# A change to a kernel

A Trainium2 kernel in raw Bass. Each change is traced through the code before it is run; then its result is given, and at the end why.

## The inputs

From the reference program:

~~~python
D_MODEL = 1024
BATCH = 1
SEQ = 1024
DEPTH = 1
DEC_BATCH = 1
DEC_SEQ = 512
PAST_LEN = 128
ATTN_WIDTH = D_MODEL // 2
CONV_WIDTH = D_MODEL - ATTN_WIDTH
HEAD_DIM = 64
N_HEADS = ATTN_WIDTH // HEAD_DIM
N_KV_HEADS = 2
KV_GROUP = N_HEADS // N_KV_HEADS
KV_WIDTH = N_KV_HEADS * HEAD_DIM
IN_WIDTH = ATTN_WIDTH + 2 * KV_WIDTH + 2 * CONV_WIDTH
CONV_K = 31
GRID_W = 64
ROPE_THETA = 10000.0
AXIS_DIM = HEAD_DIM // 2
Q_BLOCK = 128
N_EXPERTS = 16
EXPERT_FF = 2 * D_MODEL
CAPACITY_FACTOR = 2
EPS = 1e-6
kernel_name = "hymba_attn_conformer_ec_moe_encoder"
_drawn_inputs = setup_inputs
def setup_inputs(seed: int = 0) -> dict:
    key = jax.random.key(seed)
    ks = jax.random.split(key, 20)
    f32 = jnp.float32
    def nrm(k, shape, scale):
        return jax.random.normal(k, shape, f32) * scale
    def gain(k, shape):
        return 1.0 + 0.02 * jax.random.normal(k, shape, f32)
    return {
        "x_prompt": nrm(ks[0], (BATCH, SEQ, D_MODEL), 1.0),
        "x_sample": nrm(ks[1], (DEC_BATCH, DEC_SEQ, D_MODEL), 1.0),
        "attn_norm_g": gain(ks[2], (DEPTH, D_MODEL)),
        "w_in": nrm(ks[3], (DEPTH, D_MODEL, IN_WIDTH), D_MODEL ** -0.5),
        "q_norm_g": gain(ks[4], (DEPTH, HEAD_DIM)),
        "k_norm_g": gain(ks[5], (DEPTH, HEAD_DIM)),
        "conv_dw_w": nrm(ks[6], (DEPTH, CONV_K, CONV_WIDTH), CONV_K ** -0.5),
        "conv_dw_b": nrm(ks[7], (DEPTH, CONV_WIDTH), 0.02),
        "conv_ln_g": gain(ks[8], (DEPTH, CONV_WIDTH)),
        "conv_ln_b": nrm(ks[9], (DEPTH, CONV_WIDTH), 0.02),
        "attn_out_g": gain(ks[10], (DEPTH, ATTN_WIDTH)),
        "conv_out_g": gain(ks[11], (DEPTH, CONV_WIDTH)),
        "w_out": nrm(ks[12], (DEPTH, D_MODEL, D_MODEL), D_MODEL ** -0.5),
        "ffn_norm_g": gain(ks[13], (DEPTH, D_MODEL)),
        "w_router": nrm(ks[14], (DEPTH, D_MODEL, N_EXPERTS), D_MODEL ** -0.5),
        "w_gate": nrm(ks[15], (DEPTH, N_EXPERTS, D_MODEL, EXPERT_FF), D_MODEL ** -0.5),
        "w_up": nrm(ks[16], (DEPTH, N_EXPERTS, D_MODEL, EXPERT_FF), D_MODEL ** -0.5),
        "w_down": nrm(ks[17], (DEPTH, N_EXPERTS, EXPERT_FF, D_MODEL), EXPERT_FF ** -0.5),
    }
def setup_inputs(seed=0):
    import zlib
    import numpy as np
    out = dict(_drawn_inputs(seed))
    spreads = {}
    factors = {'q_norm_g': 4.269,
     'k_norm_g': 3.853,
     'conv_ln_g': 4.043,
     'conv_ln_b': 4.695,
     'attn_out_g': 4.389,
     'conv_out_g': 4.23,
     'ffn_norm_g': 4.272}
    for name, (base, spread) in spreads.items():
        noise = np.random.default_rng([zlib.crc32(name.encode()), seed]).standard_normal(out[name].shape)
        drawn = base * np.exp(spread * noise) if base else spread * noise
        out[name] = __import__('jax').numpy.asarray(drawn.astype(out[name].dtype))
    for name, factor in factors.items():
        out[name] = (out[name] * factor).astype(out[name].dtype)
    return out
~~~

## The kernel

This version passes the check below. Parts that the changes do not touch are left out, as marked.

~~~python
from contextlib import ExitStack
import concourse.bass as bass
from concourse import mybir
import numpy as np
F32 = mybir.dt.float32
F32R = mybir.dt.float32r
U32 = mybir.dt.uint32
ALU = mybir.AluOpType
ACT = mybir.ActivationFunctionType
AX_X = mybir.AxisListType.X
P = 128
D = 1024
KD = D // P
N_PROMPT, N_SAMPLE = 1024, 512
TILES = (N_PROMPT + N_SAMPLE) // P
HD = 64
NH, NKV = 8, 2
AW = NH * HD
CW = D - AW
NC_CONV = CW // P
CONV_K = 31
PAD = CONV_K // 2
ROT_TILES = N_PROMPT // P
EPS = 1e-6
NE = 16
CAP_P, CAP_S = 2 * N_PROMPT // NE, 2 * N_SAMPLE // NE
CAP = CAP_P + CAP_S
GROUPS = [(0, N_PROMPT // P, N_PROMPT, 0), (N_PROMPT // P, N_SAMPLE // P, N_SAMPLE, N_PROMPT + 2 * PAD)]
SLOT = N_PROMPT + N_SAMPLE + 4 * PAD
CHUNKS = 7
CCOLS = 256
HALF = N_PROMPT // 2
SEL_ROWS = 3 * NE
SAMPLE_ROW = 2 * NE
COL_NORM, COL_TAP, COL_BIAS = 0, KD, KD + NC_CONV * CONV_K
COLS = COL_BIAS + NC_CONV
ROW_Q, ROW_K, ROW_LNG, ROW_LNB, ROW_MIX, ROW_FFN = 0, 2 * HD, 4 * HD, 4 * HD + CW, 4 * HD + 2 * CW, 4 * HD + 2 * CW + D
ROWS = ROW_FFN + D
EC = 24
CH = 2048
RAW_SLOTS, SPLIT_SLOTS = 4, 3
PAIRS = 8
UNDER_CONV_TOK = (NC_CONV + 1) * SLOT + 2 * TILES * NKV * HD
WO_SLOTS = 7
EARLY = 2
CV, C_STD, C_RSTD, M_SSQ, M_MS, M_STD, M_RSTD = 0, 1, 2, 3, 5, 7, 9
TURN = 8
def encoder_layer_kernel(nc, x_prompt, x_sample, w_in, w_out, w_router, w_gate, w_up, w_down,
                         cols, rows, rotary, ident_in, y_prompt, y_sample):
    h_rows = nc.dram_tensor("h_rows", [N_PROMPT + N_SAMPLE, D], F32).ap()
# ... lines 51 to 56 left out
    def x_rows(t):
        src, i = (x_prompt, t) if t < ROT_TILES else (x_sample, t - ROT_TILES)
        return src[0, i * P:(i + 1) * P, :]
    def y_rows(t):
        dst, i = (y_prompt, t) if t < ROT_TILES else (y_sample, t - ROT_TILES)
        return dst[0, i * P:(i + 1) * P, :]
    with ExitStack() as ctx:
        def sem(name):
            return ctx.enter_context(nc.semaphore(name))
        def in_region(stack, name, shape, dt):
            return stack.enter_context(nc.sbuf_tensor(name, shape, dt))
        psum = ctx.enter_context(nc.psum_tensor("psum", [P, 8, 512], F32))
        ident2 = in_region(ctx, "ident2", [P, 2 * P], F32)
        ident, reversal = ident2[:, 0:P], ident2[:, P:2 * P]
        colp = in_region(ctx, "colp", [P, COLS], F32)
        tok = in_region(ctx, "tok", [P, TILES, AW], F32)
        stat = in_region(ctx, "stat", [P, TILES, 16], F32)
# ... lines 74 to 88 left out
        with ExitStack() as region:
# ... lines 90 to 109 left out
            with ExitStack() as rb:
# ... lines 111 to 162 left out
        consts_in = sem("consts_in"); tables_in = sem("tables_in")
        pads_zero = sem("pads_zero"); rot_ready = sem("rot_ready")
# ... lines 165 to 168 left out
        wi_h = sem("wi_h"); wi_l = sem("wi_l")
        pr_glu = sem("pr_glu"); glu_sig = sem("glu_sig"); glu_u = sem("glu_u")
        pr_tok = sem("pr_tok"); t_sq = sem("t_sq"); t_ssq = sem("t_ssq"); t_var = sem("t_var"); t_std = sem("t_std")
        t_rstd = sem("t_rstd"); t_norm = sem("t_norm"); rope_a = sem("rope_a"); rope_b = sem("rope_b"); rope_c = sem("rope_c")
        v_ok = sem("v_ok"); conv_tap = sem("conv_tap"); pool_tap = sem("pool_tap"); pool_mul = sem("pool_mul")
# ... lines 174 to 195 left out
        GLU_BLOCKS = [(g, c, b) for g in range(2) for c in range(NC_CONV) for b in range(GROUPS[g][2] // 512)]
        glu_no = {key: n for n, key in enumerate(GLU_BLOCKS)}
        glu_by = [sum(k[0] < g for k in GLU_BLOCKS) for g in range(3)]
        TOK_STEPS = [(g, c, t) for g in range(2) for c in range(3) for t in range(GROUPS[g][0], GROUPS[g][0] + GROUPS[g][1])]
        tok_no = {key: n for n, key in enumerate(TOK_STEPS)}
        tok_by = [sum(k[0] < g for k in TOK_STEPS) for g in range(3)]
        UNITS = [(g, h, t) for g in range(2) for h in range(NH) for t in range(GROUPS[g][0], GROUPS[g][0] + GROUPS[g][1])]
        HALVES = [GROUPS[g][2] // 512 for g, _, _ in UNITS]
        half_no = [sum(HALVES[:n]) for n in range(len(UNITS) + 1)]
        TAPS = [(0, c, k) for c in range(NC_CONV) for k in range(CONV_K)] + [(1, c, k) for c in (1, 2, 3) for k in range(CONV_K)]
        POOL_TAPS = [(1, 0, k) for k in range(CONV_K)]
        def conv_operands(g, c, k):
            T, base = GROUPS[g][2], GROUPS[g][3]
            return (conv[:, c, base + PAD:base + PAD + T], conv[:, c + 1, base + k:base + k + T],
                    colp[:, COL_TAP + c * CONV_K + k:COL_TAP + c * CONV_K + k + 1])
        NU = len(UNITS)
        PROMPT_UNITS = NH * GROUPS[0][1]
        NORM_UNIT = NU - 6
        def conv_tile_at(u):
            i = u - PROMPT_UNITS
            return i // 2 if i >= 0 and i % 2 == 0 and i // 2 < TILES else None
        def square_tile_at(u):
            i = u - PROMPT_UNITS - 4
            return i if 0 <= i < ROT_TILES else None
        def glu_bank(n):
            return 4 + 2 * (n % 2)
        def tok_bank(n):
            return 4 + n % 4
        def sample_tiles_at(g, c, t):
            ahead = ROT_TILES + t - 2 if (g, c) == (0, 2) and 2 <= t < 2 + TILES - ROT_TILES else None
            now = ROT_TILES + t - 3 if (g, c) == (0, 2) and 3 <= t < 3 + TILES - ROT_TILES else None
            return ahead, now
        def x_transposed(t):
            return psum[:, 2 * (t % 2):2 * (t % 2) + 2, :].rearrange("p a (k b) -> p (a k) b", k=4)
        def flat(banks):
            return banks.rearrange("p a b -> p (a b)")
        def wi_multiplied(eng, n):
            g, c = n // CHUNKS, n % CHUNKS
            if c < NC_CONV:
                eng.wait_ge(pr_glu, glu_no[g, c, GROUPS[g][2] // 512 - 1] + 1)
            else:
                eng.wait_ge(pr_tok, tok_no[g, c - NC_CONV, GROUPS[g][0] + GROUPS[g][1] - 1] + 1)
        def y_stored(eng):
            for i in range(2):
                eng.wait_ge(y_out[i], 16 * TILES // 2)
                eng.wait_ge(h_out[i], 16 * TILES // 2)
        def k_twice(t):
            return k_tok[:, t, :].rearrange("p (h d) -> p h d", h=NKV).unsqueeze(2).broadcast_to([P, NKV, 2, HD])
        block = ctx.enter_context(nc.Block())
        @block.sync
        def _(sp):
            def load_x(t):
                if t >= 2:
                    sp.wait_ge(xT, t - 1)
                sp.dma_start(xin[:, t % 2, :], x_rows(t)).then_inc(x_in[t % 2], 16)
            def load_wi(g, c):
                n = CHUNKS * g + c
                for hf in range(2):
                    ks = slice(hf * KD // 2, (hf + 1) * KD // 2)
                    if n >= 1:
                        sp.wait_ge(wi_l, 2 * (n - 1) + hf + 1)
                    if c < NC_CONV:
                        c0, c1 = AW + 2 * NKV * HD + c * P, AW + 2 * NKV * HD + CW + c * P
                    else:
                        c0 = (c - NC_CONV) * CCOLS
                        c1 = c0 + P
                    sp.dma_start(wi_raw[:, hf, :, 0:P], wi[:, ks, c0:c0 + P]).then_inc(wi_in[hf], 16)
                    sp.dma_start(wi_raw[:, hf, :, P:CCOLS], wi[:, ks, c1:c1 + P]).then_inc(wi_in[hf], 16)
            load_x(0)
            sp.dma_start(ident2[:, :], ident_in).then_inc(consts_in, 16)
            load_x(1)
            sp.dma_start(colp[:, :], cols).then_inc(consts_in, 16)
            load_wi(0, 0)
            load_x(2)
            load_x(3)
            sp.dma_start(rot_src, rotary).then_inc(tables_in, 16)
            sp.dma_start(rope_gain, rows[0, 0:4 * HD].partition_broadcast(P)).then_inc(tables_in, 16)
            for i, r0 in enumerate((ROW_LNG, ROW_LNB)):
                sp.dma_start(lngb[:, i, :], rows[0, r0:r0 + CW].partition_broadcast(P)).then_inc(lngb_in, 16)
            for t in range(4, ROT_TILES):
                load_x(t)
# ... lines 277 to 342 left out
                def by_head(table):
                    return table[:, x, r, :].unsqueeze(1).broadcast_to([P, heads, HD])
# ... lines 345 to 401 left out
        def _(act):
            def square_x(t):
                act.wait_ge(x_in[t % 2], 16 * (t // 2 + 1))
                i = t if t < ROT_TILES else t - ROT_TILES
                act.activation(hT_lo[:, :, i * P:(i + 1) * P], xin[:, t % 2, :].rearrange("p (k b) -> p k b", k=KD),
                               ACT.Square, accum_out=stat[:, t, 0:1]).then_inc(x_sq, 1)
                act.wait_ge(x_var, t + 1)
                act.activation(stat[:, t, 2:3], stat[:, t, 1:2], ACT.Sqrt).then_inc(x_std, 1)
            def split_x(g, t):
                i = t - GROUPS[g][0]
                act.wait_ge(xT, t + 1)
                act.copy(hT_hi[:, :, i * P:(i + 1) * P], x_transposed(t)).then_inc(hT_h, 1)
            def split_wi(g, c):
                n = CHUNKS * g + c
                if n == 0:
                    act.wait_ge(consts_in, 32)
                if n >= 2:
                    wi_multiplied(act, n - 2)
                for hf in range(2):
                    act.wait_ge(wi_in[hf], 32 * (n + 1))
                    for k in range(KD // 2):
                        kk = hf * KD // 2 + k
                        last = act.activation(wi_hi[:, n % 2, kk, :], wi_raw[:, hf, k, :], ACT.Copy,
                                              scale=colp[:, COL_NORM + kk:COL_NORM + kk + 1])
                    last.then_inc(wi_h, 1)
            for g in range(2):
# ... lines 428 to 436 left out
                for c in range(NC_CONV):
                    split_wi(g, c + 1)
                    for b in range(GROUPS[g][2] // 512):
                        n = glu_no[g, c, b]
                        act.wait_ge(pr_glu, n + 1)
                        if n >= 1:
                            act.wait_ge(glu_u, n)
                        act.activation(sig_a[:, :], psum[:, glu_bank(n) + 1, :], ACT.Sigmoid).then_inc(glu_sig, 1)
                for c in range(3):
                    if c + 1 < 3:
                        split_wi(g, NC_CONV + c + 1)
                    for t in range(t0, t0 + nt):
                        if (g, c) == (0, 2) and t == nt - 1:
                            split_wi(1, 0)
                        n = tok_no[g, c, t]
                        bank = tok_bank(n)
                        w = CCOLS if c < 2 else NKV * HD
                        act.wait_ge(pr_tok, n + 1)
                        if n >= 1:
                            act.wait_ge(t_ssq, n)
                        act.activation(sq[:, 0:w], psum[:, bank, 0:w], ACT.Square).then_inc(t_sq, 1)
                        if c == 2:
                            act.copy(val[:, t, :], psum[:, bank, w:CCOLS]).then_inc(v_ok, 1)
                        act.wait_ge(t_var, n + 1)
                        act.activation(hstat[:, n % 2, 1, 0:w // HD], hstat[:, n % 2, 0, 0:w // HD], ACT.Sqrt).then_inc(t_std, 1)
                        ahead, now = sample_tiles_at(g, c, t)
                        if ahead is not None:
                            square_x(ahead)
                        if now is not None:
                            split_x(1, now)
            wi_multiplied(act, 2 * CHUNKS - 1)
            def split_high(t):
                act.wait_ge(rope_c, tok_by[1] if t < ROT_TILES else tok_no[1, 2, t] + 1)
                if t >= 2:
                    act.wait_ge(qk_T, t - 1)
                act.copy(q_split[:, t % 2, :, 0:HD].bitcast(F32R), tok[:, t, :].rearrange("p (h d) -> p h d", h=NH)).then_inc(qk_hi, 1)
                act.copy(k_split[:, t % 2, :, 0, :].rearrange("p h (x d) -> p h x d", x=2).bitcast(F32R), k_twice(t)).then_inc(qk_hi, 1)
            split_high(0)
            for t in range(TILES):
# ... lines 476 to 511 left out
            def high_wo(k):
                act.wait_ge(wo_in[k % WO_SLOTS], 16 * (k // WO_SLOTS + 1))
                act.copy(wo_hi[:, k, :], wo_raw[:, k % WO_SLOTS, :]).then_inc(wo_h, 1)
# ... lines 515 to 521 left out
            def out_roots(n, t0, t1):
                act.wait_ge(m_var, n + 1)
                act.activation(cst[:, M_STD:M_STD + 2, t0:t1], cst[:, M_MS:M_MS + 2, t0:t1], ACT.Sqrt).then_inc(m_std, 1)
# ... lines 525 to 575 left out
            def gate_act(e, m):
                act.wait_ge(g_sum, e * PAIRS + (m + 1))
                act.activation(gsum[:, :, :], gsum[:, :, :], ACT.Silu).then_inc(g_act, 1)
            def hid_high(e, m):
                act.wait_ge(h_mul, e * PAIRS + (m + 1))
                act.copy(hid_st[:, 2 * m:2 * m + 2, 0:CAP], hid[:, :, :]).then_inc(h_hi, 1)
            def gathered_high(e):
                act.wait_ge(xg_T, e + 1)
                act.copy(xgT[:, :, 0:CAP].rearrange("p (a b) c -> p a b c", a=4),
                         psum[:, 0:4, 0:2 * CAP].rearrange("p a (b c) -> p a b c", b=2)).then_inc(xg_h, 1)
            def out_low(e):
                act.wait_ge(e_used, e * EC + EC)
                act.wait_ge(o_add, e + 1)
                act.copy(out_lo[:, :], flat(psum[CAP_S:2 * CAP_S, 6:8, :])).then_inc(o_low, 1)
# ... lines 590 to 627 left out
        def _(dve):
            conv_done = [0]
            def conv_run(n):
                for w in range(conv_done[0], min(conv_done[0] + n, len(TAPS))):
                    g, c, k = TAPS[w]
                    out, u, tap = conv_operands(g, c, k)
                    if w:
                        dve.wait_ge(conv_tap, w)
                    if k == 0:
                        dve.wait_ge(glu_u, glu_no[g, c, GROUPS[g][2] // 512 - 1] + 1)
                        if g == 1:
                            dve.wait_ge(pool_tap, len(POOL_TAPS))
                        dve.tensor_scalar(out, u, tap, colp[:, COL_BIAS + c:COL_BIAS + c + 1], ALU.mult, ALU.add
                                          ).then_inc(conv_tap, 1)
                    else:
                        dve.scalar_tensor_tensor(out=out, in0=u, scalar=tap, in1=out, op0=ALU.mult, op1=ALU.add
                                                 ).then_inc(conv_tap, 1)
                    conv_done[0] = w + 1
            def norm_x(t):
                dve.wait_ge(x_sq, t + 1)
                dve.tensor_scalar(stat[:, t, 1:2], stat[:, t, 0:1], 1.0 / D, EPS, ALU.mult, ALU.add).then_inc(x_var, 1)
                dve.wait_ge(x_std, t + 1)
                dve.reciprocal(stat[:, t, 3:4], stat[:, t, 2:3]).then_inc(x_rstd, 1)
                dve.wait_ge(x_rstd, t + 1)
                dve.tensor_scalar(xin[:, t % 2, :], xin[:, t % 2, :], stat[:, t, 3:4], None, ALU.mult).then_inc(x_norm, 1)
            def split_x(g, t):
                i = t - GROUPS[g][0]
                dve.wait_ge(hT_h, t + 1)
                dve.tensor_tensor(hT_lo[:, :, i * P:(i + 1) * P], x_transposed(t),
                                  hT_hi[:, :, i * P:(i + 1) * P].bitcast(F32), ALU.subtract).then_inc(hT_l, 1)
            def split_wi(g, c):
                n = CHUNKS * g + c
                if n == 0:
                    dve.wait_ge(consts_in, 32)
                for hf in range(2):
                    dve.wait_ge(wi_h, 2 * n + hf + 1)
                    for k in range(KD // 2):
                        kk = hf * KD // 2 + k
                        last = dve.scalar_tensor_tensor(
                            out=wi_lo[:, n % 2, kk, :], in0=wi_raw[:, hf, k, :],
                            scalar=colp[:, COL_NORM + kk:COL_NORM + kk + 1],
                            in1=wi_hi[:, n % 2, kk, :].bitcast(F32), op0=ALU.mult, op1=ALU.subtract)
                    last.then_inc(wi_l, 1)
            for g in range(2):
                t0, nt, T, base = GROUPS[g]
# ... lines 673 to 680 left out
                for c in range(NC_CONV):
                    split_wi(g, c + 1)
                    for b in range(T // 512):
                        n = glu_no[g, c, b]
                        dve.wait_ge(glu_sig, n + 1)
                        if n == 0:
                            dve.wait_ge(pads_zero, 1)
                        dve.tensor_tensor(conv[:, c + 1, base + PAD + b * 512:base + PAD + (b + 1) * 512],
                                          psum[:, glu_bank(n), :], sig_a[:, :], ALU.mult).then_inc(glu_u, 1)
                        if c >= 1 or g == 1:
                            conv_run(6 if g == 0 else 4)
                for c in range(3):
                    if c + 1 < 3:
                        split_wi(g, NC_CONV + c + 1)
                    for t in range(t0, t0 + nt):
                        if (g, c) == (0, 2) and t == nt - 1:
                            split_wi(1, 0)
                        n = tok_no[g, c, t]
                        heads = 4 if c < 2 else NKV
                        w = heads * HD
                        hs = hstat[:, n % 2, :, 0:heads]
                        dve.wait_ge(t_sq, n + 1)
                        dve.tensor_reduce(hs[:, 2, :], sq[:, 0:w].rearrange("p (h d) -> p h d", h=heads), AX_X, ALU.add
                                          ).then_inc(t_ssq, 1)
                        dve.wait_ge(t_ssq, n + 1)
                        dve.tensor_scalar(hs[:, 0, :], hs[:, 2, :], 1.0 / HD, EPS, ALU.mult, ALU.add).then_inc(t_var, 1)
                        if (g, c) != (0, 2):
                            conv_run(1)
                        dve.wait_ge(t_std, n + 1)
                        dve.reciprocal(hs[:, 2, :], hs[:, 1, :]).then_inc(t_rstd, 1)
                        dve.wait_ge(t_rstd, n + 1)
                        if n >= 2:
                            dve.wait_ge(rope_c, n - 1)
                        dve.tensor_tensor(qn[:, n % 2, 0:w].rearrange("p (h d) -> p h d", h=heads),
                                          psum[:, tok_bank(n), 0:w].rearrange("p (h d) -> p h d", h=heads),
                                          hs[:, 2, :].unsqueeze(2).broadcast_to([P, heads, HD]), ALU.mult).then_inc(t_norm, 1)
                        ahead, now = sample_tiles_at(g, c, t)
                        if ahead is not None:
                            norm_x(ahead)
                        if now is not None:
                            split_x(1, now)
            def split_low(t):
                dve.wait_ge(qk_hi, 2 * t + 2)
                qs, ks = q_split[:, t % 2, :, :], k_split[:, t % 2, :, :, :]
                dve.tensor_tensor(qs[:, :, HD:2 * HD].bitcast(F32R), tok[:, t, :].rearrange("p (h d) -> p h d", h=NH),
                                  qs[:, :, 0:HD], ALU.subtract).then_inc(qk_lo, 1)
                dve.tensor_tensor(ks[:, :, 1, :].rearrange("p h (x d) -> p h x d", x=2).bitcast(F32R), k_twice(t),
                                  ks[:, :, 0, :].rearrange("p h (x d) -> p h x d", x=2), ALU.subtract).then_inc(qk_lo, 1)
            split_low(0)
            for t in range(TILES):
# ... lines 731 to 733 left out
                dve.tensor_copy(k_st[:, :, :, t * P:(t + 1) * P],
                                psum[:, 2 + 4 * (t % 2), :].rearrange("p (h x b) -> p h x b", h=NKV, x=2)).then_inc(k_st_ok, 1)
            def max_unit(u):
                n = GROUPS[UNITS[u][0]][2]
# ... lines 738 to 761 left out
            def conv_norm(t):
                dve.scalar_tensor_tensor(out=conv_tok[:, t, :], in0=conv_tok[:, t, :], scalar=cst[:, C_RSTD, t:t + 1],
                                         in1=lngb[:, 1, :], op0=ALU.mult, op1=ALU.add).then_inc(c_ln, 1)
# ... lines 765 to 787 left out
            def low_wo(k):
                dve.wait_ge(wo_h, k + 1)
                dve.tensor_tensor(wo_lo[:, k, :], wo_raw[:, k % WO_SLOTS, :], wo_hi[:, k, :].bitcast(F32), ALU.subtract
                                  ).then_inc(wo_l, 1)
# ... lines 792 to 845 left out
            def by_tile(x):
                return lst[:, x, :].unsqueeze(2).broadcast_to([P, TILES, NE])
# ... lines 848 to 892 left out
            def lo_chunk(e, j):
                dve.wait_ge(e_hi, e * EC + (j + 1))
                dve.tensor_tensor(w_lo[:, j % SPLIT_SLOTS, :], raw[:, j % RAW_SLOTS, :],
                                  w_hi[:, j % SPLIT_SLOTS, :].bitcast(F32), ALU.subtract).then_inc(e_lo, 1)
            def gate_sum(e, m):
                dve.wait_ge(g_low, e * PAIRS + (m + 1))
                dve.wait_ge(h_mul, e * PAIRS + m)
                dve.tensor_tensor(gsum[:, :, :], psum[:, 0:2, 0:CAP], low_g[:, :, :], ALU.add).then_inc(g_sum, 1)
# ... lines 901 to 920 left out
            def out_add(e):
                dve.wait_ge(o_low, e + 1)
                dve.wait_ge(put_free, e + 1)
                dve.tensor_tensor(o_s[:, :], flat(psum[0:CAP_S, 6:8, :]), out_lo[:, :], ALU.add).then_inc(o_add, 1)
# ... lines 925 to 957 left out
        def _(pe):
            def product3(out, a_hi, a_lo, b_hi, b_lo, start, stop):
                pe.matmul(out, a_hi, b_hi, start=start, stop=False)
                pe.matmul(out, a_hi, b_lo, start=False, stop=False)
                return pe.matmul(out, a_lo, b_hi, start=False, stop=stop)
            pe.wait_ge(consts_in, 32)
            def x_transposes(t):
                pe.wait_ge(x_norm, t + 1)
                if t >= 2:
                    pe.wait_ge(hT_l, t - 1)
                for k in range(KD):
                    last = pe.transpose(x_transposed(t)[:, k, :], xin[:, t % 2, k * P:(k + 1) * P], ident[:, :])
                last.then_inc(xT, 1)
            for g in range(2):
                t0, nt, T, base = GROUPS[g]
                if g == 0:
                    for t in range(4):
                        x_transposes(t)
                for c in range(NC_CONV):
                    ch = CHUNKS * g + c
                    ws = ch % 2
                    pe.wait_ge(wi_l, 2 * ch + 2)
                    for b in range(T // 512):
                        n = glu_no[g, c, b]
                        if c == 0:
                            pe.wait_ge(hT_l, t0 + 4 * b + 4)
                        if n - glu_by[g] < 2 and g == 1:
                            pe.wait_ge(t_norm, tok_by[1])
                            pe.wait_ge(v_ok, GROUPS[0][1])
                        if n >= 2:
                            pe.wait_ge(glu_u, n - 1)
                        for half in range(2):
                            for k in range(KD):
                                ws_k = (wi_hi[:, ws, k, half * P:(half + 1) * P], wi_lo[:, ws, k, half * P:(half + 1) * P])
                                last = product3(psum[:, glu_bank(n) + half, :], *ws_k,
                                                hT_hi[:, k, b * 512:(b + 1) * 512], hT_lo[:, k, b * 512:(b + 1) * 512],
                                                k == 0, k == KD - 1)
                                if n == 0 and k % 4 == 3:
                                    x_transposes(4 + 2 * half + k // 4)
                        last.then_inc(pr_glu, 1)
                for c in range(3):
                    ch = CHUNKS * g + NC_CONV + c
                    ws = ch % 2
                    pe.wait_ge(wi_l, 2 * ch + 2)
                    for t in range(t0, t0 + nt):
                        n, i = tok_no[g, c, t], t - t0
                        if n - tok_by[g] < 4:
                            pe.wait_ge(glu_u, glu_by[g + 1])
                        else:
                            pe.wait_ge(t_norm, n - 3)
                            if c == 2 and i >= 4:
                                pe.wait_ge(v_ok, t - 3)
                        for k in range(KD):
                            last = product3(psum[:, tok_bank(n), 0:CCOLS],
                                            hT_hi[:, k, i * P:(i + 1) * P], hT_lo[:, k, i * P:(i + 1) * P],
                                            wi_hi[:, ws, k, :], wi_lo[:, ws, k, :], k == 0, k == KD - 1)
                        last.then_inc(pr_tok, 1)
                        now = sample_tiles_at(g, c, t)[1]
                        if now is not None:
                            x_transposes(now)
            for t in range(TILES):
                b0 = 4 * (t % 2)
                if t == 1:
                    pe.wait_ge(t_norm, len(TOK_STEPS))
                    pe.wait_ge(v_ok, TILES)
                pe.wait_ge(qk_lo, 2 * t + 2)
                if t >= 2:
# ... lines 1025 to 1211 left out
    both = np.stack([cos, sin]).reshape(2, ROT_TILES, P, HD).transpose(2, 0, 1, 3)
    return np.ascontiguousarray(both.astype(np.float32))
def kernel(**inputs):
# ... lines 1215 to 1217 left out
    def other_of_pair(g):
        return g.reshape(HD // 2, 2)[:, ::-1].reshape(HD)
    cols = np.concatenate([
        a["attn_norm_g"].reshape(KD, P).T,
# ... lines 1222 to 1225 left out
    rows = np.concatenate([q_g, other_of_pair(q_g), k_g, other_of_pair(k_g), a["conv_ln_g"][0], a["conv_ln_b"][0],
                           a["attn_out_g"][0], a["conv_out_g"][0], a["ffn_norm_g"][0]])[None]
# ... lines 1228 to 1234 left out
    for name, v in ins.items():
        v = np.ascontiguousarray(v)
        arrays[f"in_{name}_dram"] = v
        args.append(nc.dram_tensor(f"in_{name}_dram", v.shape, mybir.dt.from_np(v.dtype), kind="ExternalInput").ap())
    outs = [(1, N_PROMPT, D), (1, N_SAMPLE, D)]
    for i, shape in enumerate(outs):
        args.append(nc.dram_tensor(f"out_{i}_dram", shape, F32, kind="ExternalOutput").ap())
# ... lines 1242 to 1245 left out
~~~

## The check

Each version is built for the chip and then run in the instruction-level simulator with its race detector on. The run must end, and the outputs must be finite and agree with the reference within bounds. A version can fail by a data race, a semaphore race, a deadlock, NaN or inf, wrong values, a read of memory that it has not written, or a refusal by the build. The simulator fills memory that was never written with NaN and refuses most reads of bytes that still belong to an earlier tile.

## Change 1, to the kernel above

~~~diff
--- before.py
+++ after.py
@@ -27,15 +27,17 @@
 CAP = CAP_P + CAP_S
 GROUPS = [(0, N_PROMPT // P, N_PROMPT, 0), (N_PROMPT // P, N_SAMPLE // P, N_SAMPLE, N_PROMPT + 2 * PAD)]
 SLOT = N_PROMPT + N_SAMPLE + 4 * PAD
-CHUNKS = 7
+ORDER = [("glu", 0), ("tok", 0), ("glu", 1), ("tok", 1), ("glu", 2), ("glu", 3), ("tok", 2)]
+CHUNKS = len(ORDER)
 CCOLS = 256
 HALF = N_PROMPT // 2
 SEL_ROWS = 3 * NE
 SAMPLE_ROW = 2 * NE
-COL_NORM, COL_TAP, COL_BIAS = 0, KD, KD + NC_CONV * CONV_K
+COL_TAP, COL_BIAS = 0, NC_CONV * CONV_K
 COLS = COL_BIAS + NC_CONV
 ROW_Q, ROW_K, ROW_LNG, ROW_LNB, ROW_MIX, ROW_FFN = 0, 2 * HD, 4 * HD, 4 * HD + CW, 4 * HD + 2 * CW, 4 * HD + 2 * CW + D
 ROWS = ROW_FFN + D
+ROW_NORM = ROWS
 EC = 24
 CH = 2048
 RAW_SLOTS, SPLIT_SLOTS = 4, 3
@@ -107,6 +109,7 @@
                 sig_a = in_region(ra, "sig_a", [P, 512], F32)
             rot_src = tok[:, 0:2, :].rearrange("p a b -> p (a b)").rearrange("p (x t d) -> p x t d", x=2, d=HD)
             rope_gain = tok[:, 2, 0:4 * HD]
+            norm_gain = tok[:, TILES - 2:TILES, :].rearrange("p a b -> p (a b)")
             with ExitStack() as rb:
                 conv_tok = in_region(rb, "conv_tok", [P, TILES, CW], F32)
                 q_st = in_region(rb, "q_st", [P, NH, TILES * P], F32R)
@@ -160,7 +163,7 @@
             put_p = in_region(re_, "put_p", [P, 1], U32)
             put_s = in_region(re_, "put_s", [CAP_S, 1], U32)
             cur_g = in_region(re_, "cur_g", [P, 2], F32)
-        consts_in = sem("consts_in"); tables_in = sem("tables_in")
+        consts_in = sem("consts_in"); norm_in = sem("norm_in"); tables_in = sem("tables_in")
         pads_zero = sem("pads_zero"); rot_ready = sem("rot_ready")
         x_in = [sem(f"x_in{i}") for i in range(2)]
         x_sq = sem("x_sq"); x_var = sem("x_var"); x_std = sem("x_std"); x_rstd = sem("x_rstd"); x_norm = sem("x_norm")
@@ -219,22 +222,24 @@
             return i if 0 <= i < ROT_TILES else None
         def glu_bank(n):
             return 4 + 2 * (n % 2)
-        def tok_bank(n):
-            return 4 + n % 4
+        def tok_psum(n, c0, c1):
+            at = n // 2 % 2 * CCOLS
+            return psum[:, n % 2, at + c0:at + c1]
         def sample_tiles_at(g, c, t):
             ahead = ROT_TILES + t - 2 if (g, c) == (0, 2) and 2 <= t < 2 + TILES - ROT_TILES else None
             now = ROT_TILES + t - 3 if (g, c) == (0, 2) and 3 <= t < 3 + TILES - ROT_TILES else None
             return ahead, now
         def x_transposed(t):
-            return psum[:, 2 * (t % 2):2 * (t % 2) + 2, :].rearrange("p a (k b) -> p (a k) b", k=4)
+            b0 = 2 * (t % 2) if t < ROT_TILES else 2
+            return psum[:, b0:b0 + 2, :].rearrange("p a (k b) -> p (a k) b", k=4)
         def flat(banks):
             return banks.rearrange("p a b -> p (a b)")
         def wi_multiplied(eng, n):
-            g, c = n // CHUNKS, n % CHUNKS
-            if c < NC_CONV:
+            g, (kind, c) = n // CHUNKS, ORDER[n % CHUNKS]
+            if kind == "glu":
                 eng.wait_ge(pr_glu, glu_no[g, c, GROUPS[g][2] // 512 - 1] + 1)
             else:
-                eng.wait_ge(pr_tok, tok_no[g, c - NC_CONV, GROUPS[g][0] + GROUPS[g][1] - 1] + 1)
+                eng.wait_ge(pr_tok, tok_no[g, c, GROUPS[g][0] + GROUPS[g][1] - 1] + 1)
         def y_stored(eng):
             for i in range(2):
                 eng.wait_ge(y_out[i], 16 * TILES // 2)
@@ -248,20 +253,22 @@
                 if t >= 2:
                     sp.wait_ge(xT, t - 1)
                 sp.dma_start(xin[:, t % 2, :], x_rows(t)).then_inc(x_in[t % 2], 16)
-            def load_wi(g, c):
-                n = CHUNKS * g + c
+            def load_wi(g, place):
+                n = CHUNKS * g + place
+                kind, c = ORDER[place]
                 for hf in range(2):
                     ks = slice(hf * KD // 2, (hf + 1) * KD // 2)
                     if n >= 1:
                         sp.wait_ge(wi_l, 2 * (n - 1) + hf + 1)
-                    if c < NC_CONV:
+                    if kind == "glu":
                         c0, c1 = AW + 2 * NKV * HD + c * P, AW + 2 * NKV * HD + CW + c * P
                     else:
-                        c0 = (c - NC_CONV) * CCOLS
+                        c0 = c * CCOLS
                         c1 = c0 + P
                     sp.dma_start(wi_raw[:, hf, :, 0:P], wi[:, ks, c0:c0 + P]).then_inc(wi_in[hf], 16)
                     sp.dma_start(wi_raw[:, hf, :, P:CCOLS], wi[:, ks, c1:c1 + P]).then_inc(wi_in[hf], 16)
             load_x(0)
+            sp.dma_start(norm_gain[:, :], rows[0, ROW_NORM:ROW_NORM + D].partition_broadcast(P)).then_inc(norm_in, 16)
             sp.dma_start(ident2[:, :], ident_in).then_inc(consts_in, 16)
             load_x(1)
             sp.dma_start(colp[:, :], cols).then_inc(consts_in, 16)
@@ -411,19 +418,35 @@
                 i = t - GROUPS[g][0]
                 act.wait_ge(xT, t + 1)
                 act.copy(hT_hi[:, :, i * P:(i + 1) * P], x_transposed(t)).then_inc(hT_h, 1)
-            def split_wi(g, c):
-                n = CHUNKS * g + c
-                if n == 0:
-                    act.wait_ge(consts_in, 32)
+            def split_wi(g, place):
+                n = CHUNKS * g + place
                 if n >= 2:
                     wi_multiplied(act, n - 2)
                 for hf in range(2):
                     act.wait_ge(wi_in[hf], 32 * (n + 1))
-                    for k in range(KD // 2):
-                        kk = hf * KD // 2 + k
-                        last = act.activation(wi_hi[:, n % 2, kk, :], wi_raw[:, hf, k, :], ACT.Copy,
-                                              scale=colp[:, COL_NORM + kk:COL_NORM + kk + 1])
-                    last.then_inc(wi_h, 1)
+                    act.copy(wi_hi[:, n % 2, hf * KD // 2:(hf + 1) * KD // 2, :], wi_raw[:, hf, :, :]).then_inc(wi_h, 1)
+            def gate_block(g, c, b):
+                n = glu_no[g, c, b]
+                act.wait_ge(pr_glu, n + 1)
+                if n >= 1:
+                    act.wait_ge(glu_u, n)
+                act.activation(sig_a[:, :], psum[:, glu_bank(n) + 1, :], ACT.Sigmoid).then_inc(glu_sig, 1)
+            def tok_step(g, c, t):
+                n = tok_no[g, c, t]
+                w = CCOLS if c < 2 else NKV * HD
+                act.wait_ge(pr_tok, n + 1)
+                if n >= 1:
+                    act.wait_ge(t_ssq, n)
+                act.activation(sq[:, 0:w], tok_psum(n, 0, w), ACT.Square).then_inc(t_sq, 1)
+                if c == 2:
+                    act.copy(val[:, t, :], tok_psum(n, w, CCOLS)).then_inc(v_ok, 1)
+                act.wait_ge(t_var, n + 1)
+                act.activation(hstat[:, n % 2, 1, 0:w // HD], hstat[:, n % 2, 0, 0:w // HD], ACT.Sqrt).then_inc(t_std, 1)
+                ahead, now = sample_tiles_at(g, c, t)
+                if ahead is not None:
+                    square_x(ahead)
+                if now is not None:
+                    split_x(1, now)
             for g in range(2):
                 t0, nt = GROUPS[g][0], GROUPS[g][1]
                 if g == 0:
@@ -434,36 +457,17 @@
                         split_x(0, t)
                         if t == 2:
                             split_wi(0, 0)
-                for c in range(NC_CONV):
-                    split_wi(g, c + 1)
-                    for b in range(GROUPS[g][2] // 512):
-                        n = glu_no[g, c, b]
-                        act.wait_ge(pr_glu, n + 1)
-                        if n >= 1:
-                            act.wait_ge(glu_u, n)
-                        act.activation(sig_a[:, :], psum[:, glu_bank(n) + 1, :], ACT.Sigmoid).then_inc(glu_sig, 1)
-                for c in range(3):
-                    if c + 1 < 3:
-                        split_wi(g, NC_CONV + c + 1)
-                    for t in range(t0, t0 + nt):
-                        if (g, c) == (0, 2) and t == nt - 1:
-                            split_wi(1, 0)
-                        n = tok_no[g, c, t]
-                        bank = tok_bank(n)
-                        w = CCOLS if c < 2 else NKV * HD
-                        act.wait_ge(pr_tok, n + 1)
-                        if n >= 1:
-                            act.wait_ge(t_ssq, n)
-                        act.activation(sq[:, 0:w], psum[:, bank, 0:w], ACT.Square).then_inc(t_sq, 1)
-                        if c == 2:
-                            act.copy(val[:, t, :], psum[:, bank, w:CCOLS]).then_inc(v_ok, 1)
-                        act.wait_ge(t_var, n + 1)
-                        act.activation(hstat[:, n % 2, 1, 0:w // HD], hstat[:, n % 2, 0, 0:w // HD], ACT.Sqrt).then_inc(t_std, 1)
-                        ahead, now = sample_tiles_at(g, c, t)
-                        if ahead is not None:
-                            square_x(ahead)
-                        if now is not None:
-                            split_x(1, now)
+                for place, (kind, c) in enumerate(ORDER):
+                    if place + 1 < CHUNKS:
+                        split_wi(g, place + 1)
+                    if kind == "glu":
+                        for b in range(GROUPS[g][2] // 512):
+                            gate_block(g, c, b)
+                    else:
+                        for t in range(t0, t0 + nt):
+                            if (g, c) == (0, 2) and t == nt - 1:
+                                split_wi(1, 0)
+                            tok_step(g, c, t)
             wi_multiplied(act, 2 * CHUNKS - 1)
             def split_high(t):
                 act.wait_ge(rope_c, tok_by[1] if t < ROT_TILES else tok_no[1, 2, t] + 1)
@@ -649,27 +653,60 @@
                 dve.wait_ge(x_std, t + 1)
                 dve.reciprocal(stat[:, t, 3:4], stat[:, t, 2:3]).then_inc(x_rstd, 1)
                 dve.wait_ge(x_rstd, t + 1)
-                dve.tensor_scalar(xin[:, t % 2, :], xin[:, t % 2, :], stat[:, t, 3:4], None, ALU.mult).then_inc(x_norm, 1)
+                if t == 0:
+                    dve.wait_ge(norm_in, 16)
+                dve.scalar_tensor_tensor(out=xin[:, t % 2, :], in0=xin[:, t % 2, :], scalar=stat[:, t, 3:4], in1=norm_gain[:, :],
+                                         op0=ALU.mult, op1=ALU.mult).then_inc(x_norm, 1)
             def split_x(g, t):
                 i = t - GROUPS[g][0]
                 dve.wait_ge(hT_h, t + 1)
                 dve.tensor_tensor(hT_lo[:, :, i * P:(i + 1) * P], x_transposed(t),
                                   hT_hi[:, :, i * P:(i + 1) * P].bitcast(F32), ALU.subtract).then_inc(hT_l, 1)
-            def split_wi(g, c):
-                n = CHUNKS * g + c
-                if n == 0:
-                    dve.wait_ge(consts_in, 32)
+            def split_wi(g, place):
+                n = CHUNKS * g + place
                 for hf in range(2):
                     dve.wait_ge(wi_h, 2 * n + hf + 1)
-                    for k in range(KD // 2):
-                        kk = hf * KD // 2 + k
-                        last = dve.scalar_tensor_tensor(
-                            out=wi_lo[:, n % 2, kk, :], in0=wi_raw[:, hf, k, :],
-                            scalar=colp[:, COL_NORM + kk:COL_NORM + kk + 1],
-                            in1=wi_hi[:, n % 2, kk, :].bitcast(F32), op0=ALU.mult, op1=ALU.subtract)
-                    last.then_inc(wi_l, 1)
+                    ks = slice(hf * KD // 2, (hf + 1) * KD // 2)
+                    dve.tensor_tensor(wi_lo[:, n % 2, ks, :], wi_raw[:, hf, :, :], wi_hi[:, n % 2, ks, :].bitcast(F32),
+                                      ALU.subtract).then_inc(wi_l, 1)
+            def gated_block(g, c, b):
+                n = glu_no[g, c, b]
+                base = GROUPS[g][3]
+                dve.wait_ge(glu_sig, n + 1)
+                if n == 0:
+                    dve.wait_ge(pads_zero, 1)
+                    dve.wait_ge(consts_in, 32)
+                dve.tensor_tensor(conv[:, c + 1, base + PAD + b * 512:base + PAD + (b + 1) * 512],
+                                  psum[:, glu_bank(n), :], sig_a[:, :], ALU.mult).then_inc(glu_u, 1)
+                if c >= 1 or g == 1:
+                    conv_run(6 if g == 0 else 4)
+            def tok_step(g, c, t):
+                n = tok_no[g, c, t]
+                heads = 4 if c < 2 else NKV
+                w = heads * HD
+                hs = hstat[:, n % 2, :, 0:heads]
+                dve.wait_ge(t_sq, n + 1)
+                dve.tensor_reduce(hs[:, 2, :], sq[:, 0:w].rearrange("p (h d) -> p h d", h=heads), AX_X, ALU.add
+                                  ).then_inc(t_ssq, 1)
+                dve.wait_ge(t_ssq, n + 1)
+                dve.tensor_scalar(hs[:, 0, :], hs[:, 2, :], 1.0 / HD, EPS, ALU.mult, ALU.add).then_inc(t_var, 1)
+                if (g, c) != (0, 2):
+                    conv_run(1)
+                dve.wait_ge(t_std, n + 1)
+                dve.reciprocal(hs[:, 2, :], hs[:, 1, :]).then_inc(t_rstd, 1)
+                dve.wait_ge(t_rstd, n + 1)
+                if n >= 2:
+                    dve.wait_ge(rope_c, n - 1)
+                dve.tensor_tensor(qn[:, n % 2, 0:w].rearrange("p (h d) -> p h d", h=heads),
+                                  tok_psum(n, 0, w).rearrange("p (h d) -> p h d", h=heads),
+                                  hs[:, 2, :].unsqueeze(2).broadcast_to([P, heads, HD]), ALU.mult).then_inc(t_norm, 1)
+                ahead, now = sample_tiles_at(g, c, t)
+                if ahead is not None:
+                    norm_x(ahead)
+                if now is not None:
+                    split_x(1, now)
             for g in range(2):
-                t0, nt, T, base = GROUPS[g]
+                t0, nt = GROUPS[g][0], GROUPS[g][1]
                 if g == 0:
                     norm_x(0)
                     for t in range(nt):
@@ -678,47 +715,17 @@
                         split_x(0, t)
                         if t == 2:
                             split_wi(0, 0)
-                for c in range(NC_CONV):
-                    split_wi(g, c + 1)
-                    for b in range(T // 512):
-                        n = glu_no[g, c, b]
-                        dve.wait_ge(glu_sig, n + 1)
-                        if n == 0:
-                            dve.wait_ge(pads_zero, 1)
-                        dve.tensor_tensor(conv[:, c + 1, base + PAD + b * 512:base + PAD + (b + 1) * 512],
-                                          psum[:, glu_bank(n), :], sig_a[:, :], ALU.mult).then_inc(glu_u, 1)
-                        if c >= 1 or g == 1:
-                            conv_run(6 if g == 0 else 4)
-                for c in range(3):
-                    if c + 1 < 3:
-                        split_wi(g, NC_CONV + c + 1)
-                    for t in range(t0, t0 + nt):
-                        if (g, c) == (0, 2) and t == nt - 1:
-                            split_wi(1, 0)
-                        n = tok_no[g, c, t]
-                        heads = 4 if c < 2 else NKV
-                        w = heads * HD
-                        hs = hstat[:, n % 2, :, 0:heads]
-                        dve.wait_ge(t_sq, n + 1)
-                        dve.tensor_reduce(hs[:, 2, :], sq[:, 0:w].rearrange("p (h d) -> p h d", h=heads), AX_X, ALU.add
-                                          ).then_inc(t_ssq, 1)
-                        dve.wait_ge(t_ssq, n + 1)
-                        dve.tensor_scalar(hs[:, 0, :], hs[:, 2, :], 1.0 / HD, EPS, ALU.mult, ALU.add).then_inc(t_var, 1)
-                        if (g, c) != (0, 2):
-                            conv_run(1)
-                        dve.wait_ge(t_std, n + 1)
-                        dve.reciprocal(hs[:, 2, :], hs[:, 1, :]).then_inc(t_rstd, 1)
-                        dve.wait_ge(t_rstd, n + 1)
-                        if n >= 2:
-                            dve.wait_ge(rope_c, n - 1)
-                        dve.tensor_tensor(qn[:, n % 2, 0:w].rearrange("p (h d) -> p h d", h=heads),
-                                          psum[:, tok_bank(n), 0:w].rearrange("p (h d) -> p h d", h=heads),
-                                          hs[:, 2, :].unsqueeze(2).broadcast_to([P, heads, HD]), ALU.mult).then_inc(t_norm, 1)
-                        ahead, now = sample_tiles_at(g, c, t)
-                        if ahead is not None:
-                            norm_x(ahead)
-                        if now is not None:
-                            split_x(1, now)
+                for place, (kind, c) in enumerate(ORDER):
+                    if place + 1 < CHUNKS:
+                        split_wi(g, place + 1)
+                    if kind == "glu":
+                        for b in range(GROUPS[g][2] // 512):
+                            gated_block(g, c, b)
+                    else:
+                        for t in range(t0, t0 + nt):
+                            if (g, c) == (0, 2) and t == nt - 1:
+                                split_wi(1, 0)
+                            tok_step(g, c, t)
             def split_low(t):
                 dve.wait_ge(qk_hi, 2 * t + 2)
                 qs, ks = q_split[:, t % 2, :, :], k_split[:, t % 2, :, :, :]
@@ -963,63 +970,63 @@
             pe.wait_ge(consts_in, 32)
             def x_transposes(t):
                 pe.wait_ge(x_norm, t + 1)
-                if t >= 2:
+                if t >= ROT_TILES:
+                    pe.wait_ge(hT_l, t)
+                elif t >= 2:
                     pe.wait_ge(hT_l, t - 1)
                 for k in range(KD):
                     last = pe.transpose(x_transposed(t)[:, k, :], xin[:, t % 2, k * P:(k + 1) * P], ident[:, :])
                 last.then_inc(xT, 1)
+            def glu_chunk(g, c, ws):
+                t0 = GROUPS[g][0]
+                for b in range(GROUPS[g][2] // 512):
+                    n = glu_no[g, c, b]
+                    if c == 0:
+                        pe.wait_ge(hT_l, t0 + 4 * b + 4)
+                    if n >= 2:
+                        pe.wait_ge(glu_u, n - 1)
+                    for half in range(2):
+                        for k in range(KD):
+                            ws_k = (wi_hi[:, ws, k, half * P:(half + 1) * P], wi_lo[:, ws, k, half * P:(half + 1) * P])
+                            last = product3(psum[:, glu_bank(n) + half, :], *ws_k,
+                                            hT_hi[:, k, b * 512:(b + 1) * 512], hT_lo[:, k, b * 512:(b + 1) * 512],
+                                            k == 0, k == KD - 1)
+                            if n == 0 and k % 4 == 3:
+                                x_transposes(4 + 2 * half + k // 4)
+                    last.then_inc(pr_glu, 1)
+            def tok_chunk(g, c, ws):
+                t0, nt = GROUPS[g][0], GROUPS[g][1]
+                for t in range(t0, t0 + nt):
+                    n, i = tok_no[g, c, t], t - t0
+                    if n >= 4:
+                        pe.wait_ge(t_norm, n - 3)
+                        if TOK_STEPS[n - 4][1] == 2:
+                            pe.wait_ge(v_ok, TOK_STEPS[n - 4][2] + 1)
+                    for k in range(KD):
+                        last = product3(tok_psum(n, 0, CCOLS),
+                                        hT_hi[:, k, i * P:(i + 1) * P], hT_lo[:, k, i * P:(i + 1) * P],
+                                        wi_hi[:, ws, k, :], wi_lo[:, ws, k, :], k == 0, k == KD - 1)
+                    last.then_inc(pr_tok, 1)
+                    now = sample_tiles_at(g, c, t)[1]
+                    if now is not None:
+                        x_transposes(now)
+            for t in range(4):
+                x_transposes(t)
             for g in range(2):
-                t0, nt, T, base = GROUPS[g]
-                if g == 0:
-                    for t in range(4):
-                        x_transposes(t)
-                for c in range(NC_CONV):
-                    ch = CHUNKS * g + c
-                    ws = ch % 2
+                for place, (kind, c) in enumerate(ORDER):
+                    ch = CHUNKS * g + place
                     pe.wait_ge(wi_l, 2 * ch + 2)
-                    for b in range(T // 512):
-                        n = glu_no[g, c, b]
-                        if c == 0:
-                            pe.wait_ge(hT_l, t0 + 4 * b + 4)
-                        if n - glu_by[g] < 2 and g == 1:
-                            pe.wait_ge(t_norm, tok_by[1])
-                            pe.wait_ge(v_ok, GROUPS[0][1])
-                        if n >= 2:
-                            pe.wait_ge(glu_u, n - 1)
-                        for half in range(2):
-                            for k in range(KD):
-                                ws_k = (wi_hi[:, ws, k, half * P:(half + 1) * P], wi_lo[:, ws, k, half * P:(half + 1) * P])
-                                last = product3(psum[:, glu_bank(n) + half, :], *ws_k,
-                                                hT_hi[:, k, b * 512:(b + 1) * 512], hT_lo[:, k, b * 512:(b + 1) * 512],
-                                                k == 0, k == KD - 1)
-                                if n == 0 and k % 4 == 3:
-                                    x_transposes(4 + 2 * half + k // 4)
-                        last.then_inc(pr_glu, 1)
-                for c in range(3):
-                    ch = CHUNKS * g + NC_CONV + c
-                    ws = ch % 2
-                    pe.wait_ge(wi_l, 2 * ch + 2)
-                    for t in range(t0, t0 + nt):
-                        n, i = tok_no[g, c, t], t - t0
-                        if n - tok_by[g] < 4:
-                            pe.wait_ge(glu_u, glu_by[g + 1])
-                        else:
-                            pe.wait_ge(t_norm, n - 3)
-                            if c == 2 and i >= 4:
-                                pe.wait_ge(v_ok, t - 3)
-                        for k in range(KD):
-                            last = product3(psum[:, tok_bank(n), 0:CCOLS],
-                                            hT_hi[:, k, i * P:(i + 1) * P], hT_lo[:, k, i * P:(i + 1) * P],
-                                            wi_hi[:, ws, k, :], wi_lo[:, ws, k, :], k == 0, k == KD - 1)
-                        last.then_inc(pr_tok, 1)
-                        now = sample_tiles_at(g, c, t)[1]
-                        if now is not None:
-                            x_transposes(now)
+                    if kind == "glu":
+                        glu_chunk(g, c, ch % 2)
+                    else:
+                        tok_chunk(g, c, ch % 2)
             for t in range(TILES):
                 b0 = 4 * (t % 2)
-                if t == 1:
+                if t == 0:
                     pe.wait_ge(t_norm, len(TOK_STEPS))
                     pe.wait_ge(v_ok, TILES)
+                if t == 1:
+                    pe.wait_ge(glu_u, len(GLU_BLOCKS))
                 pe.wait_ge(qk_lo, 2 * t + 2)
                 if t >= 2:
                     pe.wait_ge(q_st_ok, t - 1)
@@ -1218,13 +1225,12 @@
     def other_of_pair(g):
         return g.reshape(HD // 2, 2)[:, ::-1].reshape(HD)
     cols = np.concatenate([
-        a["attn_norm_g"].reshape(KD, P).T,
         a["conv_dw_w"].reshape(CONV_K, NC_CONV, P).transpose(2, 1, 0).reshape(P, NC_CONV * CONV_K),
         a["conv_dw_b"].reshape(NC_CONV, P).T,
     ], axis=1)
     q_g, k_g = a["q_norm_g"][0], a["k_norm_g"][0]
     rows = np.concatenate([q_g, other_of_pair(q_g), k_g, other_of_pair(k_g), a["conv_ln_g"][0], a["conv_ln_b"][0],
-                           a["attn_out_g"][0], a["conv_out_g"][0], a["ffn_norm_g"][0]])[None]
+                           a["attn_out_g"][0], a["conv_out_g"][0], a["ffn_norm_g"][0], a["attn_norm_g"][0]])[None]
     ins = {
         "x_prompt": a["x_prompt"], "x_sample": a["x_sample"], "w_in": a["w_in"], "w_out": a["w_out"],
         "w_router": a["w_router"], "w_gate": a["w_gate"], "w_up": a["w_up"], "w_down": a["w_down"],
~~~

### Trace

1. Diff in order.
 - Constants: `ORDER` interleaves the projection chunks, `COL_NORM` goes, and `ROW_NORM = ROWS`.
 - `norm_gain` is a view of `tok[:, 10:12, :]`. `norm_in` is a new semaphore.
 - `tok_bank` (banks 4..7) becomes `tok_psum` (banks 0 and 1, column 0 or 256). `x_transposed` uses banks 2,3 for t >= 8.
 - `wi_multiplied` and `load_wi` go by place. A DMA fills `norm_gain`.
 - ACT: `split_wi` becomes one copy per half, plus `gate_block` and `tok_step`.
 - DVE: `norm_x` multiplies by the gain, `split_wi` becomes one subtract per half, plus `gated_block` and `tok_step`.
 - PE: new `x_transposes` wait, `glu_chunk`, `tok_chunk`, and changed waits at tiles 0 and 1 of the q/k transposes.
 - Host: attn_norm_g moves from `cols` to the end of `rows`.

2. Host layout. `COL_TAP` = 0 and `COL_BIAS` = 4*31 = 124, so `COLS` = 128. The new `cols` has 124 + 4 columns, which matches. `rows` gains 1024 entries starting at old `ROWS`, exactly where `ROW_NORM` points. The view `tok[:, 10:12, :]` is 2*512 = 1024 wide, matching `D`. Those columns agree.

3. Is `norm_gain` written before its first read and kept until its last? The DMA increments `norm_in` to 16, and `norm_x(0)` waits `norm_in` >= 16 before its `scalar_tensor_tensor`. The last reader is `norm_x(11)`, issued at (0,2), t=5. Tiles 10 and 11 of `tok` are projected only in group 1, after later `t_norm` increments on the same DVE queue, which the Trainium skill's PSUM page calls strict FIFO. The Pool rope lines are left out; their results need those `t_norm` values. All three inputs are fp32 SBUF operands, legal on DVE. The scaling by gain moves from weight to activation, the same product.

4. Weight halves. For hf=0 the slice is 0:4, for hf=1 it is 4:8; `wi_raw[:, hf, :, :]` is [128,4,256], so the shapes match. DVE waits `wi_h` >= 2n+hf+1, which implies `wi_in` through ACT. The next load waits `wi_l`, after both readers. Slot n%2 is protected by `wi_multiplied(act, n - 2)`: n=2 waits for glu 0 (`pr_glu` >= 2), n=3 for tok 0 (`pr_tok` >= 8), n=7 for glu 3. Each has been consumed by ACT's preceding places, so no cycle arises. The load loop's calls are left out; nothing printed contradicts places 0..6.

5. Could `conv_run` now ask for a `glu_u` that DVE has not issued? Group 0: tok 0 gives 8 taps of chunk 0, glu 1 gives 12 (20), tok 1 gives 8 (28), glu 2 gives 12 (40), glu 3 gives 12 (52), tok 2 gives none. Tap 31 starts chunk 1 during glu 2, after glu 1 has been written. Group 1: 56 after glu 0, 60 after tok 0, 64 after glu 1, which crosses 62 and needs prompt chunk 2, long finished. Then 68, 72, 76, 80. Sample taps begin at 124, so `pool_tap` is not needed here. `consts_in` >= 32 is waited in `gated_block` at n=0, before tap 0. The removed DVE wait is therefore replaced in time.

6. hT reuse by sample tiles. At (0,2), t=2, `square_x(8)` writes `hT_lo` position 0 after `pr_tok` for prompt tile 2, so position 0 has been multiplied. At t=3 PE transposes tile 8, and ACT overwrites position 0. Tok 2 is last in `ORDER`, so no other prompt chunk reads hT. Group 1 begins with glu 0, whose c == 0 wait is `hT_l` >= 12. Closed.

7. Transpose banks. Tile 6 uses banks 0,1. Before the first tok product, glu block b=1 waits `hT_l` >= 8, so tile 6 has been read. Tiles 8..11 all use banks 2,3; `x_transposes(9)` waits `hT_l` >= 9, so tile 8 is drained by ACT and DVE. Glu stays in banks 4..7, disjoint from tok in 0,1, so dropping the cross waits between them is sound.

8. Tok slots. By `at = n // 2 % 2 * CCOLS`, n=0 is bank 0 columns 0:256, n=1 bank 1 columns 0:256, n=2 bank 0 columns 256:512, n=3 bank 1 columns 256:512, n=4 bank 0 columns 0:256. Are the same bytes safe? n=4 waits `t_norm` >= 1, meaning step 0's last DVE read. Where step n-4 has c == 2 it also waits `v_ok` for the tile of step n-4. First, middle (n=20 waits 17) and last (n=35 waits 32) are closed on bytes.

9. Does `start=True` of n=2 damage n=0? It clears bits over bank 0, not data, and n=0's group of 24 matmuls is already issued with `stop`. TensorE matmuls complete in order, so the finished sum stays. This suspicion falls.

10. Is PE kept out of bank 0 while another engine reads it? Step 0 ends with `pr_tok` = 1. ACT then reads bank 0 with `act.activation(sq[:, 0:w], tok_psum(n, 0, w), ACT.Square)`, and DVE reads bank 0 again in the `tensor_tensor` ending in `.then_inc(t_norm, 1)`. PE goes on to n=1 in bank 1, then to n=2 in bank 0. The only guard is `if n >= 4:`, so n=2 has no wait on either read. The DVE read comes after square, reduce, scale, a conv tap, root and reciprocal.

11. A middle trip: n=10 writes bank 0 columns 256:512 and waits `t_norm` >= 7, which is step 6. Step 8 occupies bank 0 columns 0:256, and its DVE read needs `t_norm` = 9, on which PE does not wait before n=10. The last steps repeat this: n=35 in bank 1 waits 32, while step 33 in bank 1 may still be read. The old `4 + n % 4` gave each outstanding step its own bank, so its distance-4 wait covered the whole bank.

12. Could quadrants separate the parties? All are [128, ...] accesses over all four quadrants. The Trainium skill's PSUM page says a TensorE write and a ScalarE or VectorE read in one bank and quadrant collide even at disjoint columns, and that guards must go by bank. No printed wait supplies that order.

13. Tail. At t=0 PE waits all `t_norm` and `v_ok`, which frees banks 0,1. At t=1 it waits all `glu_u`, which frees banks 4..7. Both hold.

14. Weighing. Gain, conv taps, weight slots, hT reuse and glu banks are all ordered. The open place is two tok steps sharing one PSUM bank at distance 2 under a distance-4 wait, from the first prompt tok chunk on. The missing order is certain; the overlap in time is likely, as PE has no reason to pause at n=2. A PSUM bank conflict between PE and ACT or DVE is forecast. The remaining doubt is whether the check judges disjoint columns by bank.

Verdict before the run: it fails with a data race (chance of passing: 27 in 100).

### Result

The version failed with a data race.

~~~text
PsumBankConflict: PSUM bank conflict (core 0): PE WRITE(psum) and the earlier Activation READ(psum) both use PSUM bank 0, partitions 0-31, and nothing orders them: the earlier instruction is Activation instruction #33 and engine PE is only synchronized with Activation instructions through #28.
Prior Instruction I-1062 : ACT Activation wait:S[pr_tok]>=1 out=[dt.float32@sq_set:[[256, 128], [1, 256]]] in=[dt.float32@psum_set:[[4096, 128], [1, 256]], 0, 1, 0] func=ActivationFunctionType.Square  update:S[t_sq]++1
Current Instruction I-5627 :  PE Matmult out=[dt.float32@psum_set+256:[[4096, 128], [1, 256]]] in=[dt.float32r@wi_hi_set+2048:[[4096, 128], [1, 256]], dt.float32r@hT_hi_set+256:[[8192, 128], [1, 128]]] start_tensor_calc=True stop_tensor_calc=False tile_size=(128, 128) tile_position=(0, 0) 
~~~

## Trying a fix

Steps 10 and 11 found it. PE I-5627, at `psum_set+256`, is step 2's first product; Activation I-1062, instruction #33, is step 0's Square in bank 0. PE is synchronized only through #28. Same-bank steps lie two apart, so `tok_chunk` must wait for step n-2.

~~~diff
--- before.py
+++ after.py
@@ -999,8 +999,8 @@
                 for t in range(t0, t0 + nt):
                     n, i = tok_no[g, c, t], t - t0
-                    if n >= 4:
-                        pe.wait_ge(t_norm, n - 3)
-                        if TOK_STEPS[n - 4][1] == 2:
-                            pe.wait_ge(v_ok, TOK_STEPS[n - 4][2] + 1)
+                    if n >= 2:
+                        pe.wait_ge(t_norm, n - 1)
+                        if TOK_STEPS[n - 2][1] == 2:
+                            pe.wait_ge(v_ok, TOK_STEPS[n - 2][2] + 1)
                     for k in range(KD):
                         last = product3(tok_psum(n, 0, CCOLS),
~~~

`t_norm` >= n-1 means step n-2 has finished its last DVE read, which itself follows the ACT square; `v_ok` covers the value copy. Steps n-1 and n use different banks. No cycle appears: step n-2 needs only its own product, earlier rope results and sample transposes issued before product n. Steps 23 to 24 cross the groups with the same counts. What remains is a fault hidden in the left-out Pool lines or SP loads under the new chunk order, which weighs little. Chance of passing: 83 in 100.

The patched version passed the check.

The run confirms that waiting for step n-2 in the same bank satisfies the check; the patched version was not run on a chip. The forecast's "needs only its own product" is false: DVE's step n-2 also waits behind a conv tap outside (0, 2), and behind weight splits at some steps. The patch cures the fault but gives up the distance of four steps, so the two column halves of a bank no longer hold outstanding results together. Four banks in `tok_psum` would keep it, if the sample transposes left banks 2 and 3.

## Why change 1 failed

A TensorE write and a ScalarE or VectorE read of one bank and quadrant collide even at disjoint columns: the message judges the ScalarE read so, and the Trainium skill's PSUM page says it of both reads and reports a hardware error and wrong reads, so a chip would be exposed when they overlap. Before the change `4 + n % 4` protected these lines. The code leaves DVE's read of step 0 unordered too; the message does not name it.

The trace in hindsight. The forecast of failure was right, and by the real cause. Step 10 decided it: n=2 enters bank 0 with "no wait on either read"; step 12 supplied the bank rule. Recounted and holding: the waits of n=10 and n=35 in step 11, the taps of step 5, and the 24 matmuls of step 9. The result settles step 14's doubt: disjoint columns of one bank are judged by bank. Steps 3 and 4 rested partly on left-out lines, the Pool rope code and the calls of the load loop; the patched version keeps both places and passed the check. The trace named no second fault, and none showed.

To carry over. When a change packs several in-flight PSUM results into one bank, recheck that each wait distance covers every earlier read of that bank in the quadrants that the new product writes, not only reads of the same columns.
